# Two-block transformer layer with conditioned normalisation, windowed attention and gated outputs

A Trainium2 kernel in Tile, and a series of changes to it. Each change is traced through the code, then its result is given.

The kernel runs two attention blocks, A and B, over 1024 tokens and 256 context tokens, with weights, tokens, probabilities and values split into a high and a low F32R part so that several matmuls stand in for one fp32 product. Most projections accumulate in one-bank PSUM tiles, are evacuated by the scalar and vector engines, and keys, values, block B's queries and most gated outputs pass through DRAM between phases. `merge` interleaves attention steps with projection or output-weight work, with counts such as `kqv_done` saying how much of that work must precede a step. SBUF tiles share slots by tag, and Tile inserts the waits between writers, readers and the next tile of a slot; `tc.keep_in_program_order` pins a few instructions. A final loop multiplies block B's gated rows by the output weights, applies the gate and residual, and normalises.

## The inputs

The reference program's inputs, by name, type and shape:

~~~text
x: float32 [1, 1024, 1024]
c: float32 [1, 1024]
ctx: float32 [1, 256, 1024]
c_ctx: float32 [1024]
w_ada: float32 [2, 1024, 3072]
b_ada: float32 [2, 3072]
ln_g: float32 [2, 1024]
ln_b: float32 [2, 1024]
a_w_in: float32 [1, 1024, 2560]
a_w_out: float32 [1, 1024, 1024]
a_sink: float32 [1, 16]
b_w_in: float32 [1, 1024, 4096]
b_w_out: float32 [1, 1024, 1024]
b_rel_bias: float32 [1, 16, 15, 31]
~~~

## The kernel

This version passes the check below. Parts that the changes do not touch are left out, as marked.

~~~python
import math
from contextlib import ExitStack, nullcontext
import ml_dtypes
import numpy as np
import concourse.bass as bass
import concourse.tile as tile
from concourse import bacc, mybir
from concourse.bass_utils import run_bass_kernel_spmd
F32 = mybir.dt.float32
F32R = mybir.dt.float32r
BF16 = mybir.dt.bfloat16
AF = mybir.ActivationFunctionType
ALU = mybir.AluOpType
PSUM = bass.MemoryType.PSUM
DRAM = bass.MemoryType.DRAM
P = 128
D = 1024
S = 1024
C = 256
T = S + C
NH = 16
KT = D // P
ALPHA = math.sqrt(2.0)
EPS = 1e-5
NEG = -1e30
SWAP = [(j + 16) % 32 for j in range(32)]
CHUNKS = ((0, 512), (512, 512), (1024, 256))
AHEAD_A, LIFT_A = 3, 80
AHEAD_B, LIFT_B = 3, 40
BARE_B = 108
MEET_B = 14
GATED_LAST = 1 << 20
SEG = (7, 7, 7, 7, 7, 7, 6, 0)
def f32(ap):
    return ap.bitcast(F32)
class Split:
    def __init__(self, hi, lo):
        self.hi, self.lo = hi, lo
class Tokens:
    def __init__(self, pool, name):
        self.t = [
            [pool.tile([P, KT, n], F32R, tag=f"{x}{c}", bufs=1, name=f"{name}{x}{c}") for c, (_, n) in enumerate(CHUNKS)]
            for x in "hl"
        ]
    def at(self, kt, tok):
        c = min(tok.start // 512, 2)
        return [t[c][:, kt, tok.start - c * 512 : tok.stop - c * 512] for t in self.t]
class OutWeights:
    def __init__(self, pool, name):
        self.pool, self.name, self.t = pool, name, {}
    def half(self, nh):
        self.t[nh] = [self.pool.tile([P, KT, 512], F32R, tag=f"{x}{nh}", bufs=1, name=f"{self.name}{x}{nh}") for x in "hl"]
    def at(self, kt, sl):
        nh, c = sl.start // 512, sl.start // 512 * 512
        return [t[:, kt, sl.start - c : sl.stop - c] for t in self.t[nh]]
def build(tc, i, out):
# ... lines 57 to 60 left out
    def pool(name, side="left", **kw):
        st = ExitStack()
        p = st.enter_context(tc.tile_pool(name=name, bufs=1, side=side, reuse_waits="tile", **kw))
        return p, st
    dr = es.enter_context(tc.tile_pool(name="dr", bufs=1, space=DRAM))
    ps = es.enter_context(tc.tile_pool(name="ps", bufs=1, space=PSUM))
    def psbig(name):
        return ps.tile([P, 1024], F32, tag="big", bufs=2, name=name)
    def psone(name):
        return ps.tile([P, 512], F32, tag="one", bufs=4, name=name)
    cp = es.enter_context(tc.tile_pool(name="cp", bufs=1, side="left"))
    cr, cr_st = pool("cr", "right")
    cT = cp.tile([P, KT, 2], F32, name="cT")
    nc.scalar.dma_start(cT, i["cT"])
    lnc = cp.tile([P, 2, KT], F32, name="lnc")
    ident = cp.tile([P, P], F32, name="ident")
    bad = cp.tile([P, 64], F32, name="bad")[:, 0:52]
    sel = bad[:, 48:52]
    half = cr.tile([P, 56], F32, name="half")[:, 0:1]
    nc.vector.memset(half, -0.5)
    dcol = cp.tile([P, 32, 2], F32, name="dcol")
    colA = cp.tile([P, 2, KT], F32, name="colA")
    colB = cp.tile([P, 2, KT], F32, name="colB")
    kdA = dr.tile([2, 256, T], F32, name="kdA")
    vdA = dr.tile([T, 4, P], F32, name="vdA")
    ogd = dr.tile([8, P, T], F32, name="ogdA")
    ogs = dr.tile([7, 2, P, S], F32, name="ogdB")
    zdd = dr.tile([S, D], F32, name="zdd")
    zid = dr.tile([S, D], F32, name="zid")
    qdB = [dr.tile([2, P, S], F32, name=f"qdB{p}") for p in range(8)]
    kdB = [dr.tile([2, P, T], F32, name=f"kdB{p}") for p in range(8)]
    vdB = [dr.tile([T, 4, P], F32, name=f"vdB{q}") for q in range(4)]
    wp, wp_st = pool("wp", "left")
    def lift(n):
        return tc.high_priority(n) if n else nullcontext()
    def raw_tile(name):
        return wp.tile([P, 512], F32, tag="wraw", bufs=2, name=name)
    class Weights:
        def __init__(self, srcs):
            self.srcs, self.values = srcs, set()
            self.raw, self.got = {}, {}
            self.nl = self.ns = 0
            self.cap = NA
        def load(self, upto):
            while self.nl < min(upto, self.cap):
                j = self.nl
                self.raw[j] = pp.tile([P, 512], F32, tag="wraw", bufs=4, name=f"wr{j}") if j < 8 else raw_tile(f"wr{j}")
                dma(self.raw[j], self.srcs[j])
                self.nl += 1
        def split(self, upto):
            while self.ns < min(upto, self.cap):
                j = self.ns
                self.load(j + 1)
                r = self.raw.pop(j)
                if j in VALUES:
                    t = pp.tile([P, 2, 512], F32R, tag="wada", bufs=10, name=f"wv{j}")
                    hi, lo = t[:, 0], t[:, 1]
                else:
                    at = 48 if j in self.values else 0
                    hi, lo = (
                        wp.tile([P, 576], F32R, tag=x, bufs=4, name=f"{x[:2]}{j}")[:, at : at + 512] for x in ("whi", "wlo")
                    )
                nc.scalar.copy(hi, r)
                e = nc.vector if 0 < j < 8 or j >= NA and j % 2 else nc.gpsimd
                if j == 1:
                    self.second = lambda lo=lo, r=r, hi=hi: nc.vector.tensor_tensor(lo, r, f32(hi), ALU.subtract)
                else:
                    e.tensor_tensor(lo, r, f32(hi), ALU.subtract)
                self.got[j] = (hi, lo)
                self.ns += 1
    srcs, pos = [], {}
    def add_w(key, aps):
        pos[key] = len(srcs)
        srcs.extend(aps)
    KEYS, VALUES = (0, 1, 4, 5), (2, 3, 6, 7)
    for h in range(2):
        srcs.extend([i["wAk"][nt, h] for nt in range(2)] + [i["wAv"][2 * h + q] for q in range(2)])
    for p in range(8):
        add_w(("Aq", p), [i["wAq"][p, h] for h in range(2)])
        add_w(("Ag", p), [i["wAg"][p, h] for h in range(2)])
    NA = len(srcs)
    for p in range(8):
        add_w(("Bk", p), [i["wBk"][p, h] for h in range(2)])
        add_w(("Bq", p), [i["wBq"][p, h] for h in range(2)])
        if p % 2 == 0:
            add_w(("Bv", p // 2), [i["wBv"][p // 2, q] for q in range(4)])
        add_w(("Bg", p), [i["wBg"][p, h] for h in range(2)])
    w = Weights(srcs)
    for q in range(4):
        w.values.update(range(pos["Bv", q], pos["Bv", q] + 4))
    def proj_pieces(j0, u, chunks, evac):
        pieces = []
        state = {}
        def piece(ci, t0, n, kq):
            def run():
                if ci == 0 and kq == 0:
                    w.split(j0 + 2)
                    w.split(j0 + 4)
                    w.load(j0 + 6)
                if kq == 0:
                    state["ps"] = psone(f"pj{j0}_{ci}")
                pt = state["ps"]
                for kt in (kq,):
                    hi, lo = w.got[j0 + kt // 4]
                    sl = slice((kt % 4) * P, (kt % 4 + 1) * P)
                    rh, rl = u.at(kt, slice(t0, t0 + n))
                    mm(pt[:, :n], hi[:, sl], rh, start=kt == 0, stop=False)
                    mm(pt[:, :n], hi[:, sl], rl, start=False, stop=False)
                    mm(pt[:, :n], lo[:, sl], rh, start=False, stop=kt == KT - 1)
                if kq == 7:
                    evac(pt, t0, n)
            return (3 * 0.425 * n, run)
        for ci, (t0, n) in enumerate(chunks):
            for kq in range(8):
                pieces.append(piece(ci, t0, n, kq))
        return pieces
# ... lines 177 to 206 left out
    def st_tile(pl):
        return pl.tile([P, 2, 512], F32R, tag="st", bufs=2, name="st")
    def v_evac(pl, vd):
        def evac(pt, b):
            st = st_tile(pl)
            for t in range(2):
                v = st[:, t].rearrange("p (h l d) -> p h l d", h=4, l=2)
                src = pt[:, t * 256 : (t + 1) * 256].rearrange("p (h d) -> p h d", h=4)
                nc.scalar.activation(v[:, :, 0, :], src, AF.Copy, scale=0.5)
                nc.vector.scalar_tensor_tensor(v[:, :, 1, :], src, 0.5, f32(v[:, :, 0, :]), ALU.mult, ALU.subtract)
            t0 = 2 * b * P
            dma(vd[t0 : t0 + 2 * P].rearrange("(t p) h e -> p t (h e)", p=P), f32(st))
        return evac
    def g_evac(pl, g):
        def evac(pt, t0, n):
            th = pl.tile([P, 512], F32, tag="ra", bufs=1, name="th")
            nc.scalar.activation(th[:, :n], pt[:, :n], AF.Tanh, scale=0.5)
            nc.vector.scalar_tensor_tensor(
                g[:, t0 : t0 + n], th[:, :n], 1.0, pt[:, :n], ALU.add, ALU.mult
            )
        return evac
    def merge(att, fill, lead=0.0):
        ta = sum(a[0] for a in att) or 1.0
        tf = sum(f[0] for f in fill)
        ia = jf = 0
        ca = cf = 0.0
        while ia < len(att) or jf < len(fill):
            need = att[ia][2] if ia < len(att) and len(att[ia]) > 2 else 0
            if jf < len(fill) and (ia == len(att) or jf < need or cf - lead <= ca * (tf - lead) / ta):
                cf += fill[jf][0]
                fill[jf][1]()
                jf += 1
            else:
# ... lines 240 to 244 left out
    def sm_first(pl, sc, width, bias, scale, init, name, raw=None):
        s = Sub()
        s.w, s.meet, s.at = width, False, 0 if raw is None else 640 - width
        s.t = pl.tile([P, 704], F32, tag="s", bufs=3, name=f"s_{name}")
        st = pl.tile([P, 16], F32, tag="m", bufs=4, name=f"m_{name}")
        s.m, s.sum, s.rs = (st[:, x : x + 1] for x in range(3))
        raw = s.t if raw is None else raw
        outp, in1 = raw[:, s.at : s.at + width], bias
        if len(bias.shape) == 3:
            outp = outp.rearrange("p (a b) -> p a b", a=bias.shape[1])
            sc = sc.rearrange("p (a b) -> p a b", a=bias.shape[1])
        nc.vector.tensor_tensor_reduce(
            outp, sc, in1, scale, init if init is not None else 3e38, ALU.add, ALU.min, accum_out=s.m
        )
        cols = slice(s.at, s.at + width + (init is not None))
        nc.scalar.activation(s.t[:, cols], raw[:, cols], AF.Exp, bias=s.m, scale=-1.0, accum_out=s.sum)
        return s
    def sm_second(s, held=False):
        ins = nc.vector.reciprocal(s.rs, s.sum)
        if held:
# ... lines 265 to 270 left out
        nc.gpsimd.tensor_scalar(t, t, s.rs, 1.0, ALU.mult, ALU.mult)
    def sm_transpose(s, order, pt, hl, name):
        n = len(order)
        tp = psone(f"T_{name}") if n <= 4 and name[0] == "B" else psbig(f"T_{name}")
# ... lines 275 to 282 left out
    def pt_tile(pl, name):
        return Split(
            pl.tile([P, 5, 2, P], F32R, tag="pth", bufs=2, name=f"pth_{name}"),
            pl.tile([P, 5, 2, P], F32R, tag="ptl", bufs=2, name=f"ptl_{name}"),
        )
    def wo_load(src, j):
        r = f32(wp.tile([P, 512], F32R, tag="whi" if j % 2 else "wlo", bufs=4, name=f"wor{j}"))
        dma(r, src[j % 8][:, HALVES[j // 8]])
        return r
    def wo_split(wo, r, j, engines):
        kt, sl = j % 8, HALVES[j // 8]
        if kt == 0:
            wo.half(j // 8)
        hi, lo = wo.at(kt, sl)
        nc.scalar.copy(hi, r)
        engines[j % len(engines)].tensor_tensor(lo, r, f32(hi), ALU.subtract)
    def wo_piece(wo, src, j):
        wo_split(wo, wo_load(src, j), j, (nc.gpsimd, nc.vector))
    def gate_rows(dst, src):
        pg = psbig("gate")
        for j in range(KT):
            nc.tensor.transpose(pg[:, j * P : (j + 1) * P], src[:, j : j + 1].to_broadcast([P, P]), ident)
        nc.scalar.copy(dst, pg)
# ... lines 306 to 312 left out
    def ogs_load(b, alloc):
        o = []
        for k0 in range(0, KT - 1, 4):
            n = min(4, KT - 1 - k0)
            t = alloc(k0 // 4, n)
            for x in range(2):
                dma(f32(t[x]), ogs[k0 : k0 + n, x, :, b * P : (b + 1) * P].rearrange("k p t -> p k t"))
            o += [(t[0][:, k], t[1][:, k]) for k in range(n)]
        return o
    def og_home(pl, tag, bufs=1):
        t = pl.tile([P, 2, KT - 1, P], F32R, tag=tag, bufs=bufs, name="og")
        return lambda k, n: [t[:, x, 4 * k : 4 * k + n] for x in range(2)]
    def og_spare(k, n):
        return [
            wp.tile([P, 512], F32R, tag=x, bufs=4, name="og")[:, : n * P].rearrange("p (k t) -> p k t", k=n)
            for x in ("whi", "wlo")
        ]
    def og_split(pl, rs, tag):
        t = pl.tile([P, 2, KT, P], F32R, tag=tag, bufs=1, name="og")
# ... lines 332 to 338 left out
    def og_small(rs):
        o = []
        for r in rs:
            n = r.shape[1]
            h, l = (
                wp.tile([P, 512], F32R, tag=x, bufs=4, name="og")[:, : n * P].rearrange("p (k t) -> p k t", k=n)
# ... lines 345 to 350 left out
    HALVES = (slice(0, 512), slice(512, 1024))
    def part_of(y, sl):
        if len(y) == 3 and sl.start == 768:
            return y[2][:, : sl.stop - sl.start]
        nh, c = sl.start // 512, sl.start // 512 * 512
        return y[nh][:, sl.start - c : sl.stop - c]
    def out_part(y, sl, o, w, kts):
        yy = part_of(y, sl)
        for kt in kts:
            h, l = o[kt]
            wh, wl = w.at(kt, sl)
            mm(yy, h, wh, start=kt == 0, stop=False)
            mm(yy, h, wl, start=False, stop=False)
            mm(yy, l, wh, start=False, stop=kt == KT - 1)
    def ln_stats(pl, st):
        mv = pl.tile([P, 2], F32, tag="mv", bufs=2, name="mv")
        rs = pl.tile([P, 2], F32, tag="rsd", bufs=2, name="rsd")
        nc.vector.bn_aggr(mv, st)
        nc.vector.tensor_scalar(rs[:, 0:1], mv[:, 1:2], EPS, None, ALU.add)
        nc.gpsimd.tensor_tensor(rs[:, 1:2], rs[:, 0:1], half, ALU.pow)
        return mv, rs
    up, up_st = pool("uA", "left")
    uA = Tokens(up, "uA")
    ap_, ap_st = pool("apool", "right")
    pp, pp_st = pool("p0", "right")
    th0 = pp.tile([P, 4 * KT, 2], F32, name="th0")[:, 0:KT]
    sil = pp.tile([P, KT, 32], F32, name="sil")
    nc.gpsimd.memset(sil, 0.0)
    zero = pp.tile([P, 512], BF16, name="zero")
    nc.vector.memset(zero, 0.0)
    def warm(out, n):
        for _ in range(n):
            mm(out, zero[:, 0:P], zero, start=True, stop=True)
    warm(psone("warm"), 12)
    nc.scalar.activation(th0, cT, AF.Tanh, scale=0.5)
    nc.vector.scalar_tensor_tensor(th0, th0, 1.0, cT, ALU.add, ALU.mult)
    nc.vector.tensor_scalar(sil[:, :, 0:2], th0, 0.5, None, ALU.mult)
    cos = ap_.tile([P, S], F32, name="cos")
    sin = ap_.tile([P, S], F32, name="sin")
    msk = ap_.tile([P, 1152], BF16, name="msk")
    nsk = ap_.tile([P, 64], F32, name="nsk")[:, 0:NH]
    adc = pp.tile([P, 44, 2, 2], F32, name="adc")[:, 0:KT]
    def rope_evac(store, pl, bufs):
        def evac(pt, t0, n):
            if t0 >= S:
                store(pt[:, :n], t0, n)
                return
            a = pl.tile([P, 512], F32, tag="ra", bufs=bufs, name="ra")
            b = pl.tile([P, 512], F32, tag="rb", bufs=bufs, name="rb")
            nc.vector.stream_shuffle(b, pt, SWAP)
            nc.vector.tensor_tensor(a, pt, cos[:, t0 : t0 + n], ALU.mult)
            nc.gpsimd.tensor_tensor(b, b, sin[:, t0 : t0 + n], ALU.mult)
            nc.vector.tensor_tensor(a, a, b, ALU.add)
            store(a, t0, n)
        return evac
    def k_store(nt):
        def store(src, t0, n):
            st = st_tile(pp)
            nc.scalar.copy(st[:, 0, :n], src)
            nc.vector.tensor_tensor(st[:, 1, :n], src, f32(st[:, 0, :n]), ALU.subtract)
            dma(kdA[:, nt * P : (nt + 1) * P, t0 : t0 + n].rearrange("l p t -> p l t"), f32(st[:, :, :n]))
        return store
# ... lines 413 to 415 left out
    raws, wada, rows = {}, {}, {}
    def mod_load(kt, upto):
        wada[kt] = [pp.tile([P, 4, 2 * P], F32, tag="wada", bufs=10, name="wada") for _ in range(2)]
        if kt == 0:
            pp.tile([P, 16], F32, name="pp64")
        for hf in range(2):
            dma(wada[kt][hf], i["wadaC"][kt, hf])
        if kt == 0:
            dma(bad, i["bada"])
            nc.vector.tensor_scalar(bad[:, 8:16], bad[:, 8:16], 1.0, None, ALU.add)
        w.load(upto)
        raws[kt] = pp.tile([P, T], F32, tag="hraw", bufs=4, name="hraw")
        dma(raws[kt], i["hT"][:, kt, :])
    def mod_rows(kt):
        ws = wada.pop(kt)
        burst = kt > 0
        for n, hf in enumerate((1, 0) if burst else (0, 1)):
            for r in range(2):
                for x in range(2):
# ... lines 435 to 442 left out
        rows[kt] = pp.tile([P, P], F32, tag="rows", bufs=2, name="rows")
# ... lines 444 to 457 left out
    def u_make(kt):
        r = raws.pop(kt)
        for c, (t0, n) in enumerate(CHUNKS):
# ... lines 461 to 473 left out
            nc.vector.tensor_tensor(lo, x, f32(hi), ALU.subtract)
    def k_mm(kt, which=slice(None), fixed=False):
        ps = []
        for c, (t0, n) in enumerate(CHUNKS):
# ... lines 478 to 499 left out
    for kt in range(-1, KT + 1):
# ... lines 501 to 521 left out
        if kt < KT and kt >= 0:
            if kt:
                u_make(kt)
            w.split(upto[min(kt + 1, 7)])
    dma(ident, i["ident"])
    dma(lnc, i["lnc"])
    dma(cos, i["cos"])
    dma(sin, i["sin"])
    dma(nsk, i["sink"])
    nc.vector.tensor_scalar(nsk, nsk, -1.0, None, ALU.mult)
    dma(msk, i["maskA"])
    dhalf = cp.tile([P, 48, 2], F32, name="dhalf")[:, 0:24]
    gh, sums = [], []
    def dot_sum():
        if sums:
            t, acc = sums.pop()
            tc.keep_in_program_order(nc.scalar.activation(t, t, AF.Copy, scale=0.5, accum_out=acc))
    def dot_half(h, j):
        def run():
            dot_sum()
            if j == 0:
                gh[:] = ghs[2 * h : 2 * h + 2]
            acc = dhalf if h else dcol
            t = px.tile([P, 512], F32, tag="gw", bufs=2, name="gw")
            dma(t, i["wadaT"][j, :, h * 512 : (h + 1) * 512])
            o = ap_.tile([P, 512], F32, tag="ra", bufs=1, name="gj")
# ... lines 548 to 578 left out
    def q_store(p):
        def store(src, t0, n):
            if t0 == 0:
                for h in range(2):
                    qA[2 * p + h] = pq.tile([P, T], F32R, tag="qA", bufs=4, name=f"qA{2 * p + h}")
# ... lines 584 to 590 left out
    def qprojA(p):
        return proj_pieces(pos["Aq", p], uA, CHUNKS, rope_evac(q_store(p), ap_, 1))
    def gprojA(p):
        def gev(pt, t0, n):
            if t0 == 0:
                gA[p] = pq.tile([P, T], F32, tag="gA", bufs=2, name=f"gA{p}")
            g_evac(ap_, gA[p])(pt, t0, n)
        return proj_pieces(pos["Ag", p], uA, CHUNKS, gev)
    def k_load(kv, l):
        k = pq.tile([P, T], F32R, tag="kA", bufs=3, name=f"kA{kv}_{l}")
        for x in range(2):
            dma(f32(k[x * 64 : x * 64 + 64]), kdA[l, kv * 64 : kv * 64 + 64, :])
        kA[kv, l] = k
    def v_loadA(kv):
        v = pq.tile([P, 10, P], F32R, tag="vA", bufs=2, name=f"vA{kv}")
        dma(f32(v), vdA[:, kv, :].rearrange("(t p) e -> p t e", p=P))
        vA[kv] = v
    subsA = [(p, b, h) for p in range(8) for b in range(10) for h in range(2)]
    stA, ptA, pvA, rawA = {}, {}, {}, {}
    def tilesA(b):
        if b >= 8:
            return [8, 9]
        return list(range(max(0, b - 1), min(8, b + 2))) + [8, 9]
    def qkA(k):
# ... lines 615 to 619 left out
        for l in range(2):
            kk = kA[p // 2, l]
            if n:
                t0 = tilesA(b)[0] * P
                mm(sc[:, 512 - n : 512], ql, kk[:, t0 : t0 + n], start=l == 0, stop=l == 1)
            mm(sc[:, 512:768], ql, kk[:, S:T], start=l == 0, stop=l == 1)
        if b == 0:
            m = msk[:, 128:640]
# ... lines 628 to 631 left out
        else:
            m = msk[:, 0:640]
        sink = nsk[:, 2 * p + h : 2 * p + h + 1]
        with lift(LIFT_A):
            if b == 0:
                rawA[h] = px.tile([P, 704], F32, tag=f"raw{h}", bufs=1, name=f"raw{2 * p + h}")
                nc.gpsimd.tensor_copy(rawA[h][:, 640:641], sink)
            stA[k] = sm_first(px, sc[:, 512 - n : 768], n + 256, m, -0.125, sink, f"A{k}", rawA[h])
    def trA(k):
        p, b, h = subsA[k]
        if h == 0:
            ptA[p, b] = pt_tile(px, f"A{k}")
        s = stA.pop(k)
        sm_transpose(s, list(range(s.w // P)), ptA[p, b], h, f"A{k}")
    def pvA_fn(p, b, part):
        if b % 2 == 0 and part == 0:
            pvA[p] = psone(f"pvA{p}_{b}")
        o = pvA[p][:, (b % 2) * 256 : (b % 2) * 256 + 256]
        tl = tilesA(b)
        pt = ptA[p, b]
        for k, t in enumerate(tl):
            x = (pt.lo if part else pt.hi)[:, k].rearrange("p h q -> p (h q)")
            mm(o, vA[p // 2][:, t, :], x, start=k == 0 and not part, stop=part == 1 and k == len(tl) - 1)
        if not part:
            return
        del ptA[p, b]
        if b % 2 == 1:
            tmp = px.tile([P, 2, P], F32, tag="otmp", bufs=1, name="otmp")
            pv = pvA[p].rearrange("p (b h q) -> p b h q", b=2, h=2)
            heads = [(h, slice(h * 64, h * 64 + 64)) for h in range(2)]
            for h, hs in heads:
                nc.scalar.copy(tmp[hs], pv[64:128, :, h, :])
            for h, hs in heads:
                nc.vector.tensor_tensor(tmp[hs], pv[0:64, :, h, :], tmp[hs], ALU.add)
            tok = slice((b - 1) * P, (b + 1) * P)
            g = gA[p][:, tok]
            nc.gpsimd.tensor_tensor(g, tmp.rearrange("p b q -> p (b q)"), g, ALU.mult)
            if p == 7:
                dma(ogd[p][:, tok], g)
            elif b == 9:
                dma(ogd[p], gA[p])
    def att_steps(subs, qk, st, tr, pv, last_of_unit, costs, need, ahead, rise, split=False):
        seq = []
        n = len(subs)
        for k in range(-ahead, n + 2 + split):
            row = []
            def t_held(k=k):
                if k >= 0:
                    tr(k)
                if k + 2 < n:
                    with lift(rise(k)):
                        sm_second(st[k + 2], k >= 0)
            def t_piece(k=k):
                if k + 1 < n:
                    with lift(rise(k)):
                        sm_second(st[k + 1])
                if k >= 0:
                    tr(k)
            def s_piece(k=k):
                qk(k + ahead)
            def v_piece(k=k):
                pv(k - 2)
            def v_first(k=k):
                pv(k - 2, 0)
            def v_second(k=k):
                pv(k - 3, 1)
# ... lines 698 to 712 left out
    def needA(k, kq):
        p, b, _ = subsA[k]
        if b % 2 == 0 or p != min(kq // 20, 7):
            return 0
        c = (b >= 4) + (b >= 8)
        return G7_AT[c] if p == 7 else 8 * (c + 1)
    rowsA = att_steps(
        subsA, qkA, stA, trA, lambda k, x: pvA_fn(*subsA[k][:2], x), lambda k: subsA[k][2] == 1,
        (545, 545, 1090), needA, AHEAD_A, lambda k: LIFT_A, True,
    )
    pq.tile([P, 16], F32, name="pq64")
    k_load(0, 0)
    k_load(0, 1)
    v_loadA(0)
    pq.tile([P, 48], F32, name="pq192")
    ghs = []
    for h in range(2):
        for v in range(2):
            t = pq.tile([P, 512], F32, tag=f"gh{h}{v}", bufs=1, name="gh")
            dma(t, bass.AP(i["cr"].tensor, v * D + h * 512, [[0, P], [1, 512]]))
            th = pq.tile([P, T], F32, tag="gA", bufs=2, name="gth")[:, :512]
            nc.scalar.activation(th, t, AF.Tanh, scale=0.5)
            nc.vector.scalar_tensor_tensor(t, th, 1.0, t, ALU.add, ALU.mult)
            ghs.append(t)
    merge([], qprojA(0))
    px, px_st = pool("attA2", "right")
    for p in range(8):
        att = [x for row in rowsA[p * 20 : (p + 1) * 20] for x in row]
# ... lines 741 to 752 left out
        else:
# ... lines 754 to 764 left out
            def og_first():
                oA0.extend(og_small(og_load(0)))
                yA0.extend(psone(f"yA0_{nh}") for nh in range(2))
                for sl, x in zip(HALVES, ("whi", "wlo")):
                    zA0.append(f32(wp.tile([P, 512], F32R, tag=x, bufs=4, name="zA0")))
                    dma(zA0[-1], i["htok"][0][:, sl])
# ... lines 771 to 773 left out
            gts = up.tile([P, 2, D], F32, tag="l2", bufs=1, name="gates")
# ... lines 775 to 787 left out
    def u_from(b, zn):
        v = 1 if b >= 8 else 0
        tok = slice(b * P, (b + 1) * P)
        for hf in range(2):
            ks = slice(4 * hf, 4 * hf + 4)
            ut = oa.tile([P, 4, P], F32, tag="ut", bufs=1, name="ut")
# ... lines 794 to 816 left out
    for b in range(10):
        z = oa.tile([P, D], F32, tag="z", bufs=2, name="z")
# ... lines 819 to 836 left out
        st = oa.tile([P, 2, 6], F32, tag="stat", bufs=2, name="stat")
# ... lines 838 to 844 left out
        pend = (b, z)
    def k_evac(dst, pl):
        def evac(pt, t0, n):
            st = st_tile(pl[-1])
            nc.scalar.activation(st[:, 0, :n], pt[:, :n], AF.Copy, scale=0.125)
            nc.vector.scalar_tensor_tensor(st[:, 1, :n], pt[:, :n], 0.125, f32(st[:, 0, :n]), ALU.mult, ALU.subtract)
            dma(dst[:, :, t0 : t0 + n].rearrange("l p t -> p l t"), f32(st[:, :, :n]))
        return evac
    def q_evac(dst, pl):
        def evac(pt, t0, n):
            st = st_tile(pl[-1])
            nc.scalar.copy(st[:, 0, :n], pt[:, :n])
            nc.vector.tensor_tensor(st[:, 1, :n], pt[:, :n], f32(st[:, 0, :n]), ALU.subtract)
            dma(dst[:, :, t0 : t0 + n].rearrange("l p t -> p l t"), f32(st[:, :, :n]))
        return evac
# ... lines 860 to 871 left out
    mskB = bp.tile([P, 2, 384], BF16, name="mskB")
    dma(mskB, i["maskB"])
    mskT = bp.tile([P, 2, 2, P], BF16, name="mskT")
    dma(mskT, i["maskT"])
    bias = [bp.tile([P, 2, 640], F32, name=f"bias{n}") for n in range(2)]
# ... lines 877 to 879 left out
    def gprojB(p):
        def gev(pt, t0, n):
            if t0 == 0:
                gB[p] = bp.tile([P, S], F32, tag="gB", bufs=2, name=f"gB{p}")
            g_evac(bp, gB[p])(pt, t0, n)
        return proj_pieces(pos["Bg", p], uB, CHUNKS[:2], gev)
# ... lines 886 to 896 left out
    def parts_q(h):
        return (slice(0, 512), slice(512, S)) if h % 4 == 2 else (slice(0, S),)
    def parts_v(h):
        return (((0, 4), (8, 10)), ((4, 8),)) if h % 4 == 0 and h else (((0, 10),),)
    def q_load(h, tok):
        p, a = h // 2, h % 2
        for x in range(2):
            dma(f32(qB[h][x * 64 : x * 64 + 64, tok]), qdB[p][x, a * 64 : a * 64 + 64, tok])
    def v_loadB(h, tiles):
        for t0, t1 in tiles:
            src = vdB[h // 4][t0 * P : t1 * P, h % 4, :]
            dma(f32(vB[h][:, t0:t1]), src.rearrange("(t p) e -> p t e", p=P))
    def head_rest(h):
        for tok in parts_q(h)[1:]:
            q_load(h, tok)
        for tiles in parts_v(h)[1:]:
            v_loadB(h, tiles)
    def head_load(h):
        p, a = h // 2, h % 2
        qB[h] = bp.tile([P, S], F32R, tag="qB", bufs=2, name=f"qB{h}")
        q_load(h, parts_q(h)[0])
        if h == 0:
            bp.tile([P, 16], F32, name="bp64")
        for l in range(2):
            k = bp.tile([P, T], F32R, tag=f"kB{l}", bufs=2, name=f"kB{h}_{l}")
            for x in range(2):
                dma(f32(k[x * 64 : x * 64 + 64]), kdB[p][l, a * 64 : a * 64 + 64, :])
            kB[h, l] = k
        vB[h] = bp.tile([P, 10, P], F32R, tag="vB", bufs=2, name=f"vB{h}")
        v_loadB(h, parts_v(h)[0])
        if h == 0:
            bp.tile([P, 112], F32, name="bp192")
    def e_load(h):
        e = bp.tile([P, 512], F32, tag="er", bufs=2, name=f"er{h}")[:, 0:496].rearrange("p (a b) -> p a b", a=16)
        dma(e.rearrange("p a b -> p (a b)"), bass.AP(i["rel"].tensor, h * 32 * 31, [[31, 16], [1, 8], [1, 16 * 31]]))
        eB[h] = e
    def rev(a, n):
        return slice(a, a - n if a >= n else None, -1)
    def bias_make(h):
        e = eB.pop(h)
        for x in range(2):
            for d in range(3):
                ds = slice(d * P, (d + 1) * P)
                nc.vector.tensor_tensor(
                    bias[h % 2][:, x, ds].rearrange("p (a b) -> p a b", b=8),
                    e[:, rev(15, 16), rev(23 - 8 * d, 8)],
                    mskB[:, x, ds].rearrange("p (a b) -> p a b", b=8),
                    ALU.add,
                )
# ... lines 946 to 965 left out
    def trB(k):
        h, jp, r = subsB[k]
        if r == 0:
            t = bp.tile([P, 2, 5, 2, P], F32R, tag="pt", bufs=2, name=f"pt_B{k}")
# ... lines 970 to 982 left out
    def pvB_fn(h, jp):
        if later:
            later.pop(0)()
        o = psone(f"pvB{h}_{jp}")
        pt, both = ptB.pop((h, jp)), bothB.pop((h, jp))
        v = vB[h]
        ov = o.rearrange("p (r x q) -> p r x q", r=2, x=2)
        own = [(r, v[:, t, :]) for r, t in ((0, 2 * jp - 1), (1, 2 * jp + 2)) if 0 <= t < 8]
        side = h < 14 and len(own) == 2
        if side:
            for r, vt in own:
                mm(ov[:, r], vt, both[:, :, 4, r, :], start=r == 0, stop=False)
        for k, t in enumerate((2 * jp, 2 * jp + 1, 8, 9)):
            for n, x in enumerate((pt.hi, pt.lo)):
                mm(ov[:, :, 1], v[:, t, :], x[:, k], start=not side and k + n == 0, stop=k == 3 and n == 1)
                if not side and k == 0:
                    for r, vt in own:
                        mm(ov[:, r, 1], vt, x[:, 4, r, :], start=False, stop=False)
        p, a = h // 2, h % 2
        hs = slice(a * 64, a * 64 + 64)
        tmp = bp.tile([P, 2, P], F32, tag="otmp", bufs=1, name="otmp")
        ins = nc.scalar.copy(tmp[hs], ov[64:128, :, 1])
        if h >= 14:
            tc.keep_in_program_order(ins)
        for x in range(0 if side else 1, 2):
            nc.vector.tensor_tensor(tmp[hs], ov[0:64, :, x], tmp[hs], ALU.add)
        g = gB[p][hs, 2 * jp * P : 2 * (jp + 1) * P]
        nc.gpsimd.tensor_tensor(g, tmp[hs].rearrange("p r q -> p (r q)"), g, ALU.mult)
        if p == 7 and a == 1:
            later.append(lambda: for_last(slice(2 * jp * P, 2 * (jp + 1) * P)))
# ... lines 1013 to 1015 left out
    def gated_parts(p, tok):
        st = st_tile(bp)
        st = st[:, :, 0 : tok.stop - tok.start]
        nc.scalar.copy(st[:, 0], gB[p][:, tok])
        nc.vector.tensor_tensor(st[:, 1], gB[p][:, tok], f32(st[:, 0]), ALU.subtract)
        dma(ogs[p][:, :, tok].rearrange("x p t -> p x t"), f32(st))
    def for_last(tok):
        nc.scalar.copy(o7[:, 0, tok], gB[7][:, tok])
        e = nc.gpsimd if tok.stop < S else nc.vector
        e.tensor_tensor(o7[:, 1, tok], gB[7][:, tok], f32(o7[:, 0, tok]), ALU.subtract)
# ... lines 1026 to 1028 left out
    def woB_loads(js, homes):
        js = list(js)
        for home in homes:
            t = f32(home())
            for c in range(t.shape[1] // 512):
                j = js.pop(0)
                worB[j] = t[:, c * 512 : c * 512 + 512]
                dma(worB[j], i["wBo"][j % KT][:, HALVES[j // KT]])
    def woB_split(j):
        if j % KT == 0:
            woB.half(j // KT)
        r = worB.pop(j)
        hi, lo = woB.at(j % KT, HALVES[j // KT])
        nc.scalar.copy(hi, r)
        ins = (nc.gpsimd if j < KT and j % 2 else nc.vector).tensor_tensor(lo, r, f32(hi), ALU.subtract)
        if j < KT:
            tc.keep_in_program_order(ins)
    def wide_home():
        return bp.tile([P, D], F32, tag="gsil", bufs=1, name="worB")
    def raw_home():
        return raw_tile("worB")
    def small_home(x):
        return lambda: wp.tile([P, 512], F32R, tag=x, bufs=4, name="worB")
    def q_home():
        return bp.tile([P, S], F32R, tag="qB", bufs=2, name="worB")
    def k_home():
        return bp.tile([P, T], F32R, tag="kB0", bufs=2, name="worB")
# ... lines 1056 to 1072 left out
    def start_B():
        head_load(0)
    e_load(0)
    bias_make(0)
    e_load(1)
    gsil = bp.tile([P, D], F32, tag="gsil", bufs=1, name="gsil")
    gwB = {}
    zin, zvec = [], []
    def vec_load(hf):
        zvec.clear()
        for j in range(2):
            t = bp.tile([P, 512], F32, tag=f"xv{j}", bufs=1, name="xv")
            dma(t, bass.AP(i["lnr"].tensor, j * D + hf * 512, [[0, P], [1, 512]]))
            zvec.append(t)
    def zin_load(b, hf):
        t = bp.tile([P, 512], F32, tag="xin", bufs=2, name="xin")
        dma(t, zdd[b * P : (b + 1) * P, HALVES[hf]])
        zin.append((t, b, hf))
    def zin_scale():
        t, b, hf = zin.pop(0)
        ins = nc.vector.scalar_tensor_tensor(t, t, ALPHA, zvec[0], ALU.mult, ALU.mult)
        tc.keep_in_program_order(ins)
        ins = nc.vector.scalar_tensor_tensor(t, zvec[1], ALPHA, t, ALU.mult, ALU.add)
        tc.keep_in_program_order(ins)
        dma(zid[b * P : (b + 1) * P, HALVES[hf]], t)
    def gate_load(j, x):
        gwB[j, x] = bp.tile([P, 512], F32, tag="gwB", bufs=1, name=f"gwB{j}_{x}")
        if j < 0:
            if x == 0:
                dma(gsil, bass.AP(i["cr"].tensor, 0, [[0, P], [1, D]]))
        else:
            dma(gwB[j, x], i["wadaT"][24 + j][:, HALVES[x]])
    def gate_dot(j, x):
        t = gwB.pop((j, x))
        g, acc = gsil[:, HALVES[x]], dcol[:, 24 + j, 0:1]
        if j < 0:
            nc.scalar.activation(t, g, AF.Tanh, scale=0.5)
            nc.vector.scalar_tensor_tensor(g, t, 1.0, g, ALU.add, ALU.mult)
            return
        tc.keep_in_program_order(
            nc.vector.tensor_tensor_reduce(t, t, g, 0.5, acc if x else 0.0, ALU.mult, ALU.add, accum_out=acc)
        )
        if j == KT - 1 and x:
            nc.vector.tensor_tensor(dcol[:, 24:32, 0], dcol[:, 24:32, 0], bad[:, 40:48], ALU.add)
    attB = [(0.0, start_B, kqv_done[0])]
    last = 0
    for n, row in enumerate(rowsB):
        ex = []
        if n < len(subsB):
            h, jp, r = subsB[n]
            if h == 14 and jp == 0 and r == 0:
                last = len(attB)
            if 4 <= h < 12:
                c = 2 * (h - 4) + jp // 2
                if h % 4 == 0 and jp == 0 and r == 0:
                    ex.append((0.0, lambda h=h: vec_load(h // 4 - 1)))
                if 2 * (jp % 2) + r == 0:
                    ex.append((0.0, lambda c=c: zin_load(c % 8, c // 8)))
                if 2 * (jp % 2) + r == 3:
                    ex.append((0.0, zin_scale))
            if h <= KT and r == 1:
                ex.append((0.0, lambda h=h, x=jp // 2, f=gate_dot if jp % 2 else gate_load: f(h - 1, x)))
            if n == len(subsB) - 3:
                ex.append((0.0, lambda: woB_loads(range(12, 16), (q_home, k_home))))
            if h + 1 < NH and h % 4 == 1 and jp == 3 and r == 0:
                ex.append((0.0, lambda h=h: head_rest(h + 1), kqv_done[(h + 1) // 2]))
            if h and h % 4 == 0 and jp == 0 and r == 0:
                ex.append((0.0, lambda h=h: head_rest(h), kqv_done[h // 2]))
            if h + 1 < NH and r == 0:
                if jp == 1:
                    ex.append((0.0, lambda h=h: bias_make(h + 1)))
                if jp == 2:
                    ex.append((0.0, lambda h=h: head_load(h + 1), kqv_first[(h + 1) // 2]))
                    if h + 2 < NH:
                        ex.append((0.0, lambda h=h: e_load(h + 2)))
        attB += ex + row
    pre_cost = sum(f[0] for f in fillB[: kqv_done[0]])
    merge(attB[:last], fillB, lead=pre_cost + 35000.0)
    def grid_rows(t, b):
        return t.rearrange("(r c) d -> r c d", c=64)[:, 8 * b : 8 * b + 8, :]
    o7 = ub.tile([P, 2, S], F32R, tag="h2", bufs=1, name="o7")
    y0, o0, y1, o1 = [], [], [], []
    def og_first():
        o0.extend(ogs_load(0, og_home(ub, "l2")))
        y0.append(psone("yB0_0"))
    def og_next():
        o1.extend(ogs_load(1, og_spare))
        y1.append(psone("yB1_0"))
    def y_first(y, o, kt, nh):
        out_part(y, HALVES[nh], o, woB, (kt,))
    def need7(x):
        return x if len(x) < 3 else (x[0], x[1], len(fill7) if x[2] == GATED_LAST else 0)
    att = [need7(x) for x in attB[last:]]
    fill = []
    for n in range(2 * (KT - 1)):
        if n in (0, 2, 4):
            fill.append((0.0, lambda j=n // 2 + 4: woB_split(j)))
        if n == 2:
            fill.append((0.0, og_next))
        if n == 3:
            fill.append((0.0, lambda: woB_loads(range(8, 12), (raw_home, raw_home, wide_home))))
        y, o = ((y0, o0), (y1, o1))[n // (KT - 1)]
        fill.append((680.0, lambda y=y, o=o, kt=n % (KT - 1): y_first(y, o, kt, 0)))
        if n > 8 and n % 2:
            fill.append((0.0, lambda j=3 + n // 2 + n % 2: woB_split(j)))
    split = next(n for n, x in enumerate(att) if len(x) > 2 and x[2])
    merge(att[:split], fill7)
    og_first()
    merge([x[:2] for x in att[split:]], fill)
    while later:
        later.pop(0)()
    for j in sorted(worB):
        woB_split(j)
    for y, o in ((y0, o0), (y1, o1)):
        y.append(psone("yB_1"))
        for kt in range(KT - 1):
            y_first(y, o, kt, 1)
    bp_st.close()
    ob, ob_st = pool("outB", "left")
    vecs = []
    for j in range(2, 4):
        t = ob.tile([P, D], F32, name=f"vec{j}")
        dma(t, bass.AP(i["lnr"].tensor, j * D, [[0, P], [1, D]]))
        vecs.append(t)
    parts_of = {0: o0, 1: o1}
    for b in range(8):
        x = ob.tile([P, D], F32, tag="x", bufs=3, name="x")
        dma(x, grid_rows(zid, b))
        tok = slice(b * P, (b + 1) * P)
        if b < 6:
            parts_of[b + 2] = ogs_load(b + 2, og_home(ob, "og", 3))
        y = [y0, y1][b] if b < 2 else [psone(f"yB{b}_{nh}") for nh in range(3 if b == 7 else 2)]
        pairs = parts_of.pop(b) + [(o7[:, 0, tok], o7[:, 1, tok])]
        cuts = (0, 512, 768, 1024) if b == 7 else (0, 512, D)
        parts = [slice(*c) for c in zip(cuts, cuts[1:])]
        for sl in parts:
            out_part(y, sl, pairs, woB, range(KT) if b > 1 else (KT - 1,))
        if b == 0:
            g1 = ob.tile([P, D], F32, name="g1")
            gate_rows(g1, dcol[:, 24:32, 0])
        z = ob.tile([P, D], F32, tag="z", bufs=3, name="z")
        st = ob.tile([P, 3, 6], F32, tag="stat", bufs=2, name="stat")
        for j, sl in enumerate(parts):
            nc.vector.tensor_tensor(z[:, sl], part_of(y, sl), g1[:, sl], ALU.mult)
            nc.vector.tensor_tensor(z[:, sl], z[:, sl], x[:, sl], ALU.add)
# ... lines 1218 to 1231 left out
def halves(w):
    n = w.shape[1] // P
    return np.ascontiguousarray(w.reshape(2, 4, P, n, P).transpose(3, 0, 2, 1, 4)).reshape(n, 2, P, 512)
def quarters(w):
    n = w.shape[1] // 256
    return np.ascontiguousarray(w.reshape(4, 2, P, n, 256).transpose(3, 0, 2, 1, 4)).reshape(n, 4, P, 512)
# ... lines 1238 to 1266 left out
def kernel(x, c, ctx, c_ctx, w_ada, b_ada, ln_g, ln_b, a_w_in, a_w_out, a_sink, b_w_in, b_w_out, b_rel_bias):
# ... lines 1268 to 1274 left out
    sel = np.kron(np.eye(2, dtype=np.float32), np.tile(np.eye(32, 2, dtype=np.float32), (2, 1)))
# ... lines 1276 to 1307 left out
    ins = {
        k: nc.dram_tensor(f"in_{k}", a.shape, mybir.dt.from_np(a.dtype), kind="ExternalInput").ap() for k, a in arrays.items()
    }
    o = nc.dram_tensor("out_h", (S, D), F32, kind="ExternalOutput").ap()
# ... lines 1312 to 1316 left out
~~~

## The check

Each version is built for the chip and then run in the instruction-level simulator with its race detector on. The run must end, and the outputs must be finite and agree with the reference within bounds. A version can fail by a data race (a PSUM bank conflict among them), a semaphore race, a deadlock, NaN or inf, wrong values, a read of memory that it has not written, or a refusal by the build. The simulator fills memory that was never written with NaN and refuses most reads of bytes that still belong to an earlier tile. Tile gives a tile its slot at its first write; tiles of one tag take their slots in the order in which the code first writes them, while other ready work may be reordered; a deadlock over slots is found when the kernel is built.

## Change 1, to the kernel above

This one passes the check and is taken as given; a later change starts from it.

~~~diff
--- before.py
+++ after.py
@@ -116,10 +116,8 @@
                     t = pp.tile([P, 2, 512], F32R, tag="wada", bufs=10, name=f"wv{j}")
                     hi, lo = t[:, 0], t[:, 1]
                 else:
-                    at = 48 if j in self.values else 0
-                    hi, lo = (
-                        wp.tile([P, 576], F32R, tag=x, bufs=4, name=f"{x[:2]}{j}")[:, at : at + 512] for x in ("whi", "wlo")
-                    )
+                    hi = wp.tile([P, 512], F32R, tag="whi", bufs=4, name=f"wh{j}")
+                    lo = wp.tile([P, 512], F32R, tag="wlo", bufs=4, name=f"wl{j}")
                 nc.scalar.copy(hi, r)
                 e = nc.vector if 0 < j < 8 or j >= NA and j % 2 else nc.gpsimd
                 if j == 1:
@@ -146,8 +144,6 @@
             add_w(("Bv", p // 2), [i["wBv"][p // 2, q] for q in range(4)])
         add_w(("Bg", p), [i["wBg"][p, h] for h in range(2)])
     w = Weights(srcs)
-    for q in range(4):
-        w.values.update(range(pos["Bv", q], pos["Bv", q] + 4))
     def proj_pieces(j0, u, chunks, evac):
         pieces = []
         state = {}
~~~

## Change 2, on top of change 1

~~~diff
--- before.py
+++ after.py
@@ -70,13 +70,13 @@
         return ps.tile([P, 512], F32, tag="one", bufs=4, name=name)
     cp = es.enter_context(tc.tile_pool(name="cp", bufs=1, side="left"))
     cr, cr_st = pool("cr", "right")
+    ident = cp.tile([P, P], F32, name="ident")
     cT = cp.tile([P, KT, 2], F32, name="cT")
     nc.scalar.dma_start(cT, i["cT"])
-    lnc = cp.tile([P, 2, KT], F32, name="lnc")
-    ident = cp.tile([P, P], F32, name="ident")
     bad = cp.tile([P, 64], F32, name="bad")[:, 0:52]
     sel = bad[:, 48:52]
-    half = cr.tile([P, 56], F32, name="half")[:, 0:1]
+    lnc = cp.tile([P, 2, KT], F32, name="lnc")
+    half = cr.tile([P, 1], F32, name="half")
     nc.vector.memset(half, -0.5)
     dcol = cp.tile([P, 32, 2], F32, name="dcol")
     colA = cp.tile([P, 2, KT], F32, name="colA")
@@ -97,7 +97,7 @@
         return wp.tile([P, 512], F32, tag="wraw", bufs=2, name=name)
     class Weights:
         def __init__(self, srcs):
-            self.srcs, self.values = srcs, set()
+            self.srcs = srcs
             self.raw, self.got = {}, {}
             self.nl = self.ns = 0
             self.cap = NA
@@ -241,7 +241,7 @@
     def sm_first(pl, sc, width, bias, scale, init, name, raw=None):
         s = Sub()
         s.w, s.meet, s.at = width, False, 0 if raw is None else 640 - width
-        s.t = pl.tile([P, 704], F32, tag="s", bufs=3, name=f"s_{name}")
+        s.t = pl.tile([P, 656], F32, tag="s", bufs=3, name=f"s_{name}")
         st = pl.tile([P, 16], F32, tag="m", bufs=4, name=f"m_{name}")
         s.m, s.sum, s.rs = (st[:, x : x + 1] for x in range(3))
         raw = s.t if raw is None else raw
@@ -384,8 +384,8 @@
     cos = ap_.tile([P, S], F32, name="cos")
     sin = ap_.tile([P, S], F32, name="sin")
     msk = ap_.tile([P, 1152], BF16, name="msk")
-    nsk = ap_.tile([P, 64], F32, name="nsk")[:, 0:NH]
-    adc = pp.tile([P, 44, 2, 2], F32, name="adc")[:, 0:KT]
+    nsk = ap_.tile([P, NH], F32, name="nsk")
+    adc = pp.tile([P, KT, 2, 2], F32, name="adc")
     def rope_evac(store, pl, bufs):
         def evac(pt, t0, n):
             if t0 >= S:
@@ -412,8 +412,6 @@
     raws, wada, rows = {}, {}, {}
     def mod_load(kt, upto):
         wada[kt] = [pp.tile([P, 4, 2 * P], F32, tag="wada", bufs=10, name="wada") for _ in range(2)]
-        if kt == 0:
-            pp.tile([P, 16], F32, name="pp64")
         for hf in range(2):
             dma(wada[kt][hf], i["wadaC"][kt, hf])
         if kt == 0:
@@ -526,7 +524,7 @@
     dma(nsk, i["sink"])
     nc.vector.tensor_scalar(nsk, nsk, -1.0, None, ALU.mult)
     dma(msk, i["maskA"])
-    dhalf = cp.tile([P, 48, 2], F32, name="dhalf")[:, 0:24]
+    dhalf = cp.tile([P, 24, 2], F32, name="dhalf")
     gh, sums = [], []
     def dot_sum():
         if sums:
@@ -630,7 +628,7 @@
         sink = nsk[:, 2 * p + h : 2 * p + h + 1]
         with lift(LIFT_A):
             if b == 0:
-                rawA[h] = px.tile([P, 704], F32, tag=f"raw{h}", bufs=1, name=f"raw{2 * p + h}")
+                rawA[h] = px.tile([P, 656], F32, tag=f"raw{h}", bufs=1, name=f"raw{2 * p + h}")
                 nc.gpsimd.tensor_copy(rawA[h][:, 640:641], sink)
             stA[k] = sm_first(px, sc[:, 512 - n : 768], n + 256, m, -0.125, sink, f"A{k}", rawA[h])
     def trA(k):
@@ -716,11 +714,9 @@
         subsA, qkA, stA, trA, lambda k, x: pvA_fn(*subsA[k][:2], x), lambda k: subsA[k][2] == 1,
         (545, 545, 1090), needA, AHEAD_A, lambda k: LIFT_A, True,
     )
-    pq.tile([P, 16], F32, name="pq64")
     k_load(0, 0)
     k_load(0, 1)
     v_loadA(0)
-    pq.tile([P, 48], F32, name="pq192")
     ghs = []
     for h in range(2):
         for v in range(2):
@@ -911,8 +907,6 @@
         p, a = h // 2, h % 2
         qB[h] = bp.tile([P, S], F32R, tag="qB", bufs=2, name=f"qB{h}")
         q_load(h, parts_q(h)[0])
-        if h == 0:
-            bp.tile([P, 16], F32, name="bp64")
         for l in range(2):
             k = bp.tile([P, T], F32R, tag=f"kB{l}", bufs=2, name=f"kB{h}_{l}")
             for x in range(2):
@@ -920,10 +914,8 @@
             kB[h, l] = k
         vB[h] = bp.tile([P, 10, P], F32R, tag="vB", bufs=2, name=f"vB{h}")
         v_loadB(h, parts_v(h)[0])
-        if h == 0:
-            bp.tile([P, 112], F32, name="bp192")
     def e_load(h):
-        e = bp.tile([P, 512], F32, tag="er", bufs=2, name=f"er{h}")[:, 0:496].rearrange("p (a b) -> p a b", a=16)
+        e = bp.tile([P, 16, 31], F32, tag="er", bufs=2, name=f"er{h}")
         dma(e.rearrange("p a b -> p (a b)"), bass.AP(i["rel"].tensor, h * 32 * 31, [[31, 16], [1, 8], [1, 16 * 31]]))
         eB[h] = e
     def rev(a, n):
~~~

The change trims padded tiles, removes five unused spacer tiles and the `values` set, and allocates `ident` first. Two things are to be checked: whether 656 columns in the `s` and `raw` tiles cover every column that is written or read, the sink at 640 included, and whether the `[P, 16, 31]` tile in `e_load` gives its DMA and `bias_make` the same elements.

Every block A call passes `rawA[h]`, so `s.at` is `640 - width`. Widths are 512 at b 0 and at most 640, from three neighbours and two context tiles in `tilesA`. The reduction writes columns `s.at` to 639, the `tensor_copy` writes the sink at `640:641`, and `cols` ends at 641. In block B the `bias` tiles are 640 wide and `s.at` is 0 without a `raw`, so the end is again 641 or less. With 656 columns every access fits, and the sink column stays untouched by the reduction.

`[P, 16, 31]` holds 496 columns, and the DMA's source has 16·8 = 128 partitions of 496 elements. Element (a, b) is flat column 31a + b, as in the earlier `[:, 0:496]` view. `bias_make` reads rows 15 to 0 and columns 23–16, 15–8 and 7–0, all below 31.

`half`, `nsk`, `adc` and `dhalf` keep the shapes of their views. The spacers' `tile()` results are dropped and never written, so no access depends on them. `ident` shares its tag with nothing.

Verdict: it passes the check.

Result: the version passed the check.

## Change 3, on top of change 2

~~~diff
--- before.py
+++ after.py
@@ -369,7 +369,7 @@
     uA = Tokens(up, "uA")
     ap_, ap_st = pool("apool", "right")
     pp, pp_st = pool("p0", "right")
-    th0 = pp.tile([P, 4 * KT, 2], F32, name="th0")[:, 0:KT]
+    th0 = pp.tile([P, KT, 2], F32, name="th0")
     sil = pp.tile([P, KT, 32], F32, name="sil")
     nc.gpsimd.memset(sil, 0.0)
     zero = pp.tile([P, 512], BF16, name="zero")
@@ -1065,24 +1065,6 @@
     e_load(1)
     gsil = bp.tile([P, D], F32, tag="gsil", bufs=1, name="gsil")
     gwB = {}
-    zin, zvec = [], []
-    def vec_load(hf):
-        zvec.clear()
-        for j in range(2):
-            t = bp.tile([P, 512], F32, tag=f"xv{j}", bufs=1, name="xv")
-            dma(t, bass.AP(i["lnr"].tensor, j * D + hf * 512, [[0, P], [1, 512]]))
-            zvec.append(t)
-    def zin_load(b, hf):
-        t = bp.tile([P, 512], F32, tag="xin", bufs=2, name="xin")
-        dma(t, zdd[b * P : (b + 1) * P, HALVES[hf]])
-        zin.append((t, b, hf))
-    def zin_scale():
-        t, b, hf = zin.pop(0)
-        ins = nc.vector.scalar_tensor_tensor(t, t, ALPHA, zvec[0], ALU.mult, ALU.mult)
-        tc.keep_in_program_order(ins)
-        ins = nc.vector.scalar_tensor_tensor(t, zvec[1], ALPHA, t, ALU.mult, ALU.add)
-        tc.keep_in_program_order(ins)
-        dma(zid[b * P : (b + 1) * P, HALVES[hf]], t)
     def gate_load(j, x):
         gwB[j, x] = bp.tile([P, 512], F32, tag="gwB", bufs=1, name=f"gwB{j}_{x}")
         if j < 0:
@@ -1097,9 +1079,7 @@
             nc.scalar.activation(t, g, AF.Tanh, scale=0.5)
             nc.vector.scalar_tensor_tensor(g, t, 1.0, g, ALU.add, ALU.mult)
             return
-        tc.keep_in_program_order(
-            nc.vector.tensor_tensor_reduce(t, t, g, 0.5, acc if x else 0.0, ALU.mult, ALU.add, accum_out=acc)
-        )
+        nc.vector.tensor_tensor_reduce(t, t, g, 0.5, acc if x else 0.0, ALU.mult, ALU.add, accum_out=acc)
         if j == KT - 1 and x:
             nc.vector.tensor_tensor(dcol[:, 24:32, 0], dcol[:, 24:32, 0], bad[:, 40:48], ALU.add)
     attB = [(0.0, start_B, kqv_done[0])]
@@ -1110,27 +1090,15 @@
             h, jp, r = subsB[n]
             if h == 14 and jp == 0 and r == 0:
                 last = len(attB)
-            if 4 <= h < 12:
-                c = 2 * (h - 4) + jp // 2
-                if h % 4 == 0 and jp == 0 and r == 0:
-                    ex.append((0.0, lambda h=h: vec_load(h // 4 - 1)))
-                if 2 * (jp % 2) + r == 0:
-                    ex.append((0.0, lambda c=c: zin_load(c % 8, c // 8)))
-                if 2 * (jp % 2) + r == 3:
-                    ex.append((0.0, zin_scale))
             if h <= KT and r == 1:
                 ex.append((0.0, lambda h=h, x=jp // 2, f=gate_dot if jp % 2 else gate_load: f(h - 1, x)))
             if n == len(subsB) - 3:
                 ex.append((0.0, lambda: woB_loads(range(12, 16), (q_home, k_home))))
-            if h + 1 < NH and h % 4 == 1 and jp == 3 and r == 0:
-                ex.append((0.0, lambda h=h: head_rest(h + 1), kqv_done[(h + 1) // 2]))
-            if h and h % 4 == 0 and jp == 0 and r == 0:
-                ex.append((0.0, lambda h=h: head_rest(h), kqv_done[h // 2]))
             if h + 1 < NH and r == 0:
                 if jp == 1:
                     ex.append((0.0, lambda h=h: bias_make(h + 1)))
                 if jp == 2:
-                    ex.append((0.0, lambda h=h: head_load(h + 1), kqv_first[(h + 1) // 2]))
+                    ex.append((0.0, lambda h=h: head_load(h + 1), kqv_done[(h + 1) // 2]))
                     if h + 2 < NH:
                         ex.append((0.0, lambda h=h: e_load(h + 2)))
         attB += ex + row
~~~

The change shrinks `th0`, removes `vec_load`, `zin_load`, `zin_scale` and the `head_rest` calls, gates `head_load` on `kqv_done`, and leaves `gate_dot`'s reduction free to be reordered. Two things are to be checked: whether all rows of `zid` that the output loop loads are written beforehand, and whether all of `qB[h]` and `vB[h]` is loaded before the attention of head `h` reads it.

The only printed write of `zid` is `dma(zid[b * P : (b + 1) * P, HALVES[hf]], t)` in `zin_scale`. Its 16 calls go, while the output loop keeps `dma(x, grid_rows(zid, b))`. All 1024 rows are therefore unwritten, which is one fault. That loop stands after all the attention merges and `bp_st.close()`, so an earlier read comes first.

`head_load(h)` loads only `parts_q(h)[0]` and `parts_v(h)[0]`; the remainder belonged to `head_rest`, whose two calls are removed. For h = 2, `h % 4 == 2` makes `parts_q` return `slice(0, 512)` and `slice(512, S)`, so no DMA writes columns 512 to 1023 of `qB[2]`. Gating on `kqv_done` moves the load in time but adds no column.

Tag `qB` has `bufs=2`. Head 0 and head 1 fill both slots, and `qB[2]` takes the slot of `qB[0]`. Head 2 has four `jp` of 256 tokens. At jp = 2 its queries start at column 512, where the bytes are still those of head 0. A chip would silently use head 0's queries there.

Verdict: it reads memory that it has not written, or goes out of bounds.

Result: the version read memory that it had not written, or went out of bounds.

~~~text
RuntimeError: Attempt to read data for sbuf tensor qB2_9353 (id: 1193) accessed memory that's potentially conflicting with
  - qB0_8877 (line 908, 
~~~

## Change 4, to the kernel above

~~~diff
--- before.py
+++ after.py
@@ -989,13 +989,17 @@
         ov = o.rearrange("p (r x q) -> p r x q", r=2, x=2)
         own = [(r, v[:, t, :]) for r, t in ((0, 2 * jp - 1), (1, 2 * jp + 2)) if 0 <= t < 8]
         side = h < 14 and len(own) == 2
+        edge = h < 14 and len(own) == 1
+        if edge:
+            r, vt = own[0]
+            mm(ov[:, :, 0], vt, both[:, :, 4, r, :], start=True, stop=False)
         if side:
             for r, vt in own:
                 mm(ov[:, r], vt, both[:, :, 4, r, :], start=r == 0, stop=False)
         for k, t in enumerate((2 * jp, 2 * jp + 1, 8, 9)):
             for n, x in enumerate((pt.hi, pt.lo)):
-                mm(ov[:, :, 1], v[:, t, :], x[:, k], start=not side and k + n == 0, stop=k == 3 and n == 1)
-                if not side and k == 0:
+                mm(ov[:, :, 1], v[:, t, :], x[:, k], start=not (side or edge) and k + n == 0, stop=k == 3 and n == 1)
+                if not (side or edge) and k == 0:
                     for r, vt in own:
                         mm(ov[:, r, 1], vt, x[:, 4, r, :], start=False, stop=False)
         p, a = h // 2, h % 2
@@ -1006,6 +1010,9 @@
             tc.keep_in_program_order(ins)
         for x in range(0 if side else 1, 2):
             nc.vector.tensor_tensor(tmp[hs], ov[0:64, :, x], tmp[hs], ALU.add)
+        if edge:
+            for part in (ov[0:64, 0, 0], ov[0:64, 1, 0], ov[64:128, 1, 0]):
+                nc.vector.tensor_tensor(tmp[hs, r], part, tmp[hs, r], ALU.add)
         g = gB[p][hs, 2 * jp * P : 2 * (jp + 1) * P]
         nc.gpsimd.tensor_tensor(g, tmp[hs].rearrange("p r q -> p (r q)"), g, ALU.mult)
         if p == 7 and a == 1:
~~~

The change gives `pvB_fn` an `edge` path that multiplies a lone neighbour tile against `both` into `ov[:, :, 0]` and adds the pieces on the vector engine. Two things are to be checked: whether the `ov[:, :, 1]` matmuls, now without a `start`, begin from cleared written-bits, and whether the three `part` slices match the order of the halves in `both` and land in row `r` of `tmp`.

The `psone` tile has 512 fp32 columns, one 2 KiB bank, and `v[:, t, :]` gives 128 output rows. The `edge` matmul is the first into it, with `start=True` on `ov[:, :, 0]`, columns 0–127 and 256–383. The Trainium skill's "PSUM — Partial Sum Buffer" states that this clears the written bits of the whole bank over the quadrants written, all four here, and sets only its own columns. The eight matmuls on `ov[:, :, 1]` use columns 128–255 and 384–511. The first finds clear bits and overwrites, seven add, and no other `start` follows.

`both[:, :, 4, r, :]` sends half 0 to `ov[:, 0, 0]` and half 1 to `ov[:, 1, 0]`. The `side` path uses half 0 from partitions 0–63 and half 1 from both partition halves. The three `part` slices are these same three products, `[0:64, 0, 0]`, `[0:64, 1, 0]` and `[64:128, 1, 0]`. Both other `for r, vt in own` loops are skipped, so `r` is still `own[0]`'s, and each addition lands in `tmp[hs, r]` with one PSUM input.

Verdict: it passes the check.

Result: the version passed the check.

## Change 5, on top of change 2

~~~diff
--- before.py
+++ after.py
@@ -369,7 +369,7 @@
     uA = Tokens(up, "uA")
     ap_, ap_st = pool("apool", "right")
     pp, pp_st = pool("p0", "right")
-    th0 = pp.tile([P, 4 * KT, 2], F32, name="th0")[:, 0:KT]
+    th0 = pp.tile([P, KT, 2], F32, name="th0")
     sil = pp.tile([P, KT, 32], F32, name="sil")
     nc.gpsimd.memset(sil, 0.0)
     zero = pp.tile([P, 512], BF16, name="zero")
@@ -1153,8 +1153,8 @@
     att = [need7(x) for x in attB[last:]]
     fill = []
     for n in range(2 * (KT - 1)):
-        if n in (0, 2, 4):
-            fill.append((0.0, lambda j=n // 2 + 4: woB_split(j)))
+        if n < 4:
+            fill.append((0.0, lambda j=n + 4: woB_split(j)))
         if n == 2:
             fill.append((0.0, og_next))
         if n == 3:
@@ -1178,17 +1178,21 @@
     bp_st.close()
     ob, ob_st = pool("outB", "left")
     vecs = []
-    for j in range(2, 4):
+    for j in range(4):
         t = ob.tile([P, D], F32, name=f"vec{j}")
         dma(t, bass.AP(i["lnr"].tensor, j * D, [[0, P], [1, D]]))
+        if j < 2:
+            nc.gpsimd.tensor_scalar(t, t, ALPHA, 0.0, ALU.mult, ALU.add)
         vecs.append(t)
     parts_of = {0: o0, 1: o1}
     for b in range(8):
         x = ob.tile([P, D], F32, tag="x", bufs=3, name="x")
-        dma(x, grid_rows(zid, b))
+        dma(x, grid_rows(zdd, b))
         tok = slice(b * P, (b + 1) * P)
         if b < 6:
             parts_of[b + 2] = ogs_load(b + 2, og_home(ob, "og", 3))
+        nc.gpsimd.tensor_tensor(x, x, vecs[0], ALU.mult)
+        nc.gpsimd.tensor_tensor(x, x, vecs[1], ALU.add)
         y = [y0, y1][b] if b < 2 else [psone(f"yB{b}_{nh}") for nh in range(3 if b == 7 else 2)]
         pairs = parts_of.pop(b) + [(o7[:, 0, tok], o7[:, 1, tok])]
         cuts = (0, 512, 768, 1024) if b == 7 else (0, 512, D)
~~~

The change shrinks `th0`, splits output weights 4 to 7 in the first four fill steps, and has the output loop scale `zdd` itself rather than load `zid`. Two things are to be checked: whether each `woB_split(j)` finds `worB[j]` loaded and its in-order instructions free of circular slot waits, and whether every use of the four-entry `vecs` picks the `lnr` row it needs.

Steps n = 0 to 3 now split j = 4 to 7, one each. None of these has `j % KT == 0`, so none calls `woB.half`, and all four are appended before `woB_loads(range(8, 12), ...)` at n == 3. They wait for none of those loads, so their in-order instructions close no circle with them; the loads of `worB[4]` to `worB[7]` stand in lines left out. Each split writes the columns that it wrote before, and the ones for kt 4 to 6 still precede `y_first` for that kt.

`vecs` now holds `lnr` rows 0 and 1 times `ALPHA` at positions 0 and 1, and rows 2 and 3 at positions 2 and 3. The two new gpsimd lines use positions 0 and 1 and compute `ALPHA` · (`zdd` · row 0 + row 1), the value that `zin_scale` put into `zid`. In the version it starts from, `for j in range(2, 4)` appends just two tiles, so row 2 is `vecs[0]` and row 3 is `vecs[1]`, and the uses of the list, in lines left out, were written for those positions.

The diff edits none of those uses. They now take scaled rows 0 and 1 where rows 2 and 3 are needed, so the outputs are finite but wrong.

Verdict: it gives wrong values.

Result: the version gave wrong values.

~~~text
output 0 (1, 1024, 1024): relative error 4.297e-01 (under 2e-2 is asked for); farthest at (0, 332, 6): -9.333396911621094 for -5.635864734649658
~~~
